# A change to a kernel

A Trainium2 kernel in raw Bass. Each change is traced through the code before it is run; then its result is given, and at the end why.

## The inputs

From the reference program:

~~~python
D_MODEL = 1024
BATCH = 1
SEQ = 128
DEPTH = 1
DEC_BATCH = 1
DEC_SEQ = 512
PAST_LEN = 128
GRID_W = 64
EPS = 1e-6
POOL_WIDTH = 256
POOL_GROUPS = 4
POOL_WINDOWS = (2, 4, 8, 16)
HYENA_WIDTH = 256
HYENA_BANDS = 16
HYENA_EMB = 1 + 2 * HYENA_BANDS
HYENA_FFN = 64
SCONV_WIDTH = 256
NA_HEADS = 8
NA_HEAD_DIM = 64
NA_WIDTH = NA_HEADS * NA_HEAD_DIM
NA_ROWS = 8
NA_COLS = 16
QBLK_COLS = 16
KBLK_COLS = 32
CTX_QBLK = 128
N_BRANCH = 4
IN_WIDTH = POOL_WIDTH + 3 * HYENA_WIDTH + 3 * SCONV_WIDTH + 3 * NA_WIDTH
MOE_GROUPS = 4
MOE_EXPERTS_PER_GROUP = 8
MOE_TOP_K = 2
MOE_D_FF = 256
kernel_name = 'hybrid_dit_step'
~~~

The reference program's inputs, by name, type and shape:

~~~text
x_prompt: float32 [1, 128, 1024]
x_sample: float32 [1, 512, 1024]
cache_k: float32 [1, 1, 128, 8, 64]
cache_v: float32 [1, 1, 128, 8, 64]
c: float32 [1, 1024]
c_ctx: float32 [1024]
w_ada: float32 [1, 1024, 6144]
b_ada: float32 [1, 6144]
norm_mix: float32 [1, 1024]
w_in: float32 [1, 1024, 3328]
w_gate: float32 [1, 1024, 4096]
b_gate: float32 [1, 4096]
pool_w: float32 [1, 4, 64, 64]
pool_scale: float32 [1, 256]
hyena_conv: float32 [1, 3, 768]
hyena_f1: float32 [1, 33, 64]
hyena_fb1: float32 [1, 64]
hyena_f2: float32 [1, 64, 64]
hyena_fb2: float32 [1, 64]
hyena_f3: float32 [1, 64, 256]
hyena_freq: float32 [1, 64]
hyena_decay: float32 [1, 256]
hyena_bias: float32 [1, 256]
sconv_w: float32 [1, 3, 256]
na_rpb: float32 [1, 8, 15, 31]
w_br_a: float32 [1, 256, 1024]
w_br_b: float32 [1, 256, 1024]
w_br_c: float32 [1, 256, 1024]
w_br_d: float32 [1, 512, 1024]
w_out: float32 [1, 1024, 1024]
norm_ffn: float32 [1, 1024]
w_route_group: float32 [1, 1024, 4]
b_route_group: float32 [1, 4]
w_route_exp: float32 [1, 4, 1024, 8]
b_route_exp: float32 [1, 4, 8]
w_e_gate: float32 [1, 4, 8, 1024, 256]
w_e_up: float32 [1, 4, 8, 1024, 256]
w_e_down: float32 [1, 4, 8, 256, 1024]
norm_final: float32 [1024]
~~~

## The kernel

This version passes the check below. Parts that the changes do not touch are left out, as marked.

~~~python
from contextlib import ExitStack
import numpy as np
import concourse.bass as bass
from concourse import mybir
F32 = mybir.dt.float32
U32 = mybir.dt.uint32
I32 = mybir.dt.int32
ALU = mybir.AluOpType
ACT = mybir.ActivationFunctionType
AX = mybir.AxisListType
P = 128
D = 1024
KD = D // P
TC, TL = 128, 512
T = TC + TL
NT = T // P
GRID_W = 64
HEADS, HD = 8, 64
NG, NE, FF = 4, 8, 256
EXPERTS = NG * NE
# ... lines 21 to 23 left out
PAD = 8
# ... lines 25 to 29 left out
RPB_PAD = 64
# ... lines 31 to 34 left out
TAB = 640
CHUNK = [[(64, 128, 1), (0, 64, 4)], [(0, 128, 1), (128, 128, 2)], [(0, 128, 2), (128, 128, 3)],
         [(0, 128, 3), (128, 64, 5)]]
CAP = 64
HD2 = D // 2
BLOCKS = -(-T // CAP)
LIST = BLOCKS * CAP
NPAIR = 2 * T
NOV = 20
FIXED, WIDE, PAIRED = 2, 8, 12
LONE = EXPERTS - PAIRED
HALFCAP = CAP // 2
# ... lines 47 to 71 left out
def pair(t):
    return [("p", t), ("pm", t), ("pn", t), ("p", t + 1)]
def layout(items):
    at, out = 0, {}
    for name, n in items:
        out[name] = (at, at + n)
        at += n
# ... lines 79 to 85 stand in the diff
             ("hyena_bias", 2), ("hyena_conv", 18), ("sconv_w", 6), ("fb1", 1), ("fb2", 1), ("freq", 1)])
def constants():
    f = np.float32
    blob = np.zeros((P, CB["_"][1]), f)
    def put(name, v):
        blob[:v.shape[0], CB[name][0]:CB[name][1]] = v
# ... lines 92 to 94 left out
    put("before", i[:, None] < i[None, :])
    dist = np.concatenate([np.abs(np.arange(TC) - TC // 2) / (TC / 2), np.abs(np.arange(TL) - TL // 2) / (TL / 2)])
    put("negdist", -dist.reshape(NT, P).T)
    put("gid", np.tile(np.arange(NG) - 64.0, (P, 1)))
# ... lines 99 to 104 stand in the diff
    for s, L in enumerate((TC, TL)):
        for side in range(2):
            t = np.arange(PAD) + side * (L - PAD)
            w = win[:, :, None]
            cnt = np.clip(t - w // 2 + w, 0, L) - np.clip(t - w // 2, 0, L)
# ... lines 110 to 116 left out
    put("place", np.tile(np.arange(2 * CAP), (P, 1)))
# ... lines 118 to 146 left out
    lists = np.full((EXPERTS, LIST), 2.0 * NPAIR, f)
# ... lines 148 to 154 left out
HALVES = {3 * i + h: (4 + i, h) for i in range(8) for h in range(2)}
def make_steps():
# ... lines 157 to 164 left out
    for b in range(len(BRANCHES)):
        for dj in range(KD):
# ... lines 167 to 176 left out
            if n == 0:
                s += [("ckT",)]
            s += [("br", b, dj)]
# ... lines 180 to 195 stand in the diff
assert len(AT) == len(STEPS)
def loads_of(step):
    k = step[0]
# ... lines 199 to 204 left out
    if k == "gate":
        n = step[1] * KD + step[2]
        early = [("ada",) + HALVES[n]] if n in HALVES else []
        return early + [("gate", step[1], step[2] // 2)]
    if k == "part":
# ... lines 210 to 216 stand in the diff
SLOTF = 2048
LAST = {}
for _s in STEPS:
# ... lines 220 to 235 left out
def build(nc, I, O):
    with ExitStack() as ctx:
        def sb(name, n, parts=P, dt=F32):
            return ctx.enter_context(nc.sbuf_tensor(name, [parts, n], dt))
        def sem(name):
            return ctx.enter_context(nc.semaphore(name))
        cb = sb("constants", CB["_"][1])
        colv = sb("colv", CV["_"][1])
# ... lines 244 to 250 stand in the diff
        a1 = small[:, 38:54].rearrange("p (k m) -> p k m", k=2)
        RA = sb("hT_region", KD * T)
        RR = sb("ring_region", (RING + HELD) * SLOTF)
        RY = sb("mixer_region", 6 * T)
        RQ = sb("qkv_region", 12 * T)
        RP = sb("padded_region", 8 * WPAD)
        RD = sb("dft_region", 8 * NBL + 2 * NBC + 6 * TL + 2 * TC)
        RB = sb("bias_region", 1792)
        RH = sb("hyena_region", 8800)
        def c_(name, parts=P):
            return cb[0:parts, CB[name][0]:CB[name][1]]
# ... lines 262 to 264 left out
        hT = RA[:, :].rearrange("p (k t) -> p k t", k=KD)
# ... lines 266 to 273 left out
        x1 = RQ[:, 4 * T:12 * T].rearrange("p (t d) -> p t d", t=NT)
# ... lines 275 to 291 left out
        merged = RD[:, 0:KD * T].rearrange("p (k t) -> p k t", k=KD)
# ... lines 293 to 301 left out
        bias = [RB[:, TAB * h:TAB * (h + 1)] if h < 2 else RH[:, TAB * (h - 2):TAB * (h - 1)] for h in range(HEADS)]
        hb = 6 * TAB
# ... lines 304 to 316 left out
        rowb = RH[:, 0:8 * D].rearrange("p (i d) -> p i d", i=8)
        h2row = RY[:, 0:2 * D].rearrange("p (i d) -> p i d", i=2)
        junk = RY[:, 2 * D:3 * D]
        pwb = ctx.enter_context(nc.sbuf_tensor("pool_w_blocks", [P, 2, P], F32))
        wA = small[:, 0:5]
# ... lines 322 to 327 stand in the diff
            nonlocal b0
# ... lines 329 to 339 stand in the diff
        fl5 = take(2 * BLOCKS)
        ovs = take(NOV * BLOCKS)
        ovr = take(2 * NOV + 1)
        ovi = sb("further_lists", 2 * NOV + 1)
        cnt = take(2)
        idx = [RB[:, EXPERTS * b:EXPERTS * (b + 1)] for b in range(2)]
        idxo = RB[:, 64:66]
# ... lines 347 to 352 stand in the diff
        keys = RB[0:EXPERTS, 768:800]
        kcol, rank, narrow, paired, opening = (RB[0:EXPERTS, 800 + i:801 + i] for i in range(5))
        expert_ids = RB[0:1, 832:864]
        cum = RB[:, 864:1056].rearrange("p (t e) -> p t e", e=EXPERTS)
        atplace = RP[:, 3 * D:3 * D + 2 * NT * 2 * CAP].rearrange("p (n j) -> p n j", j=2 * CAP)
# ... lines 358 to 397 left out
        psum_full = [sem(f"psum_full{i}") for i in range(4)]
        psum_free = [sem(f"psum_free{i}") for i in range(4)]
        ring_full = [sem(f"ring_full{i}") for i in range(RING + HELD)]
# ... lines 401 to 406 stand in the diff
        win_in, val_out, val_in = sem("window_in"), sem("values_out"), sem("values_in")
        h2_out = [sem(f"h2_out{i}") for i in range(2)]
        bias_in = [sem(f"bias_in{i}") for i in range(2)]
        x_again, kv_out, y_out = sem("x_again"), sem("kv_out"), sem("y_out")
        dve_own, act_own, pool_own = sem("dve_own"), sem("act_own"), sem("pool_own")
        (vec_done, scT_done, ssq_done, rms_done, xn_done, mod1_done, modulated, ident_in, rows_cleared, sin_in, sin_out, env_done, filt_done,
         abs_done, conv_done, u_done, hs_done, ysp_done, ya_pooled, yb_done, yc_done, padded_read, bias_ready01,
         bias_ready, exp_in, exp_out, merged_add, orow_done, mod_done, x1_done, ssq2_done, rms2_done,
         h2a_done, h2_done, gexp_in, gexp_out, mask_done, slots_done, flags_done, sel_done, list_ready) = (
            sem(n) for n in ("vec_done", "scT_done", "ssq_done", "rms_done", "xn_done", "mod1_done", "modulated", "ident_in", "rows_cleared", "sin_in",
# ... lines 417 to 421 left out
        def ps(step):
            return pair_ps[AT[step] % 4]
        def computed(eng, step):
            eng.wait_ge(psum_full[AT[step] % 4], AT[step] // 4 + 1)
        def drained(eng, step):
            eng.wait_ge(psum_free[AT[step] % 4], AT[step] // 4 + 1)
        def frees(ins, step):
            ins.then_inc(psum_free[AT[step] % 4], 1)
        def loaded(eng, name):
            slot, nth, _ = PLACE[name]
            eng.wait_ge(ring_full[slot], 16 * nth)
            return ring[slot]
        class Own:
            def __init__(self, eng, s):
                self.eng, self.s, self.n = eng, s, 0
            def put(self, ins):
                self.n += 1
                ins.then_inc(self.s, 1)
            def wait(self):
                self.eng.wait_ge(self.s, self.n)
            def link(self, ins):
                self.put(ins)
                self.wait()
# ... lines 445 to 484 left out
        def _(sp):
# ... lines 486 to 490 left out
            for name, _ in LOADS:
                at_slot, _, reader = PLACE[name]
# ... lines 493 to 511 left out
                if name == ("branch", 3, 1):
                    computed(sp, ("O", 4 * NT - 1))
                    sp.wait_ge(kv_out, 32)
                    sp.dma_start(x1[:, 0, :], I["x_prompt"][0]).then_inc(x_again, 16)
# ... lines 516 to 526 left out
            def load_down(e, s, done):
                for f in range(2):
                    src = wd[e][:, f, :] if isinstance(e, int) else wd[bass.ds(e, 1)].rearrange("a p k n -> (a p) k n")[:, f, :]
                    sp.dma_start(wsets[s][2][f], src).then_inc(done, 16)
# ... lines 531 to 537 stand in the diff
            sp.wait_ge(h2_done, NT)
            def expert_at(pos):
                return sp.value_load(expert_ids[0:1, pos:pos + 1].bitcast(I32), min_val=0, max_val=EXPERTS - 1)
            sp.wait_ge(ids_ready, 1)
# ... lines 542 to 544 left out
            before = None
            for pos in range(SETS, EXPERTS):
                e = expert_at(pos)
                sp.wait_ge(gu_full, END[pos - SETS] + 1)
                load_up(e, pos % SETS, w_full[pos % SETS])
                if pos > SETS:
                    sp.wait_ge(dn_full, END[pos - 1 - SETS] + 1)
                    load_down(before, (pos - 1) % SETS, wd_full[(pos - 1) % SETS])
                before = e
            sp.wait_ge(dn_full, END[EXPERTS - 1 - SETS] + 1)
            load_down(before, (EXPERTS - 1) % SETS, wd_full[(EXPERTS - 1) % SETS])
            n = n_further(sp)
            sp.wait_ge(dn_full, NBLK)
# ... lines 558 to 575 left out
        def _(pool):
            own = Own(pool, pool_own)
# ... lines 578 to 671 left out
            def router_weights():
                pool.dma_start(wroute[:, :, 0:NG], I["w_route_group"][0].rearrange("(k p) n -> p k n", p=P)
                               ).then_inc(route_in, 16)
                for g in range(NG):
                    pool.dma_start(wroute[:, :, NG + NE * g:NG + NE * (g + 1)],
                                   I["w_route_exp"][0, g].rearrange("(k p) n -> p k n", p=P)).then_inc(route_in, 16)
                pool.dma_start(rbias[:, 0:NG], I["b_route_group"][0].partition_broadcast(P)).then_inc(route_in, 16)
                pool.dma_start(rbias[:, NG:36], I["b_route_exp"][0].rearrange("g e -> (g e)").partition_broadcast(P)
                               ).then_inc(route_in, 16)
            for b in range(1, 4):
# ... lines 682 to 684 left out
                for dj in range(KD):
                    drained(pool, ("br", b, dj))
                    pool.tensor_tensor(merged[:, dj, :], merged[:, dj, :], gtmp, ALU.add).then_inc(merged_add, 1)
            for t in range(NT):
                k = 0 if t == 0 else 1
                pool.wait_ge(h2a_done, t + 1)
                if t == 0:
                    pool.wait_ge(rows_in, 128)
                pool.tensor_tensor(h2row[:, t % 2, :], h2row[:, t % 2, :], rowb[:, 6 + k, :], ALU.add
                                   ).then_inc(h2_done, 1)
                pool.wait_ge(h2_done, t + 1)
                for s in range(2):
# ... lines 697 to 704 stand in the diff
                pool.indirect_dma_start(xg[b], None, hid_rows, bass.IndirectOffsetOnAxis(ap=idx_ap, axis=0),
                                        bounds_check=2 * NPAIR - 1, oob_is_err=False).then_inc(xg_full[b], 16)
            def scatter(b, idx_ap):
                pool.indirect_dma_start(out_rows, bass.IndirectOffsetOnAxis(ap=idx_ap, axis=0), yg[b], None,
                                        bounds_check=2 * NPAIR - 1, oob_is_err=False).then_inc(y_sent[b], 16)
# ... lines 710 to 715 left out
            drained(pool, ("perm",))
# ... lines 717 to 761 left out
        def _(act):
            own = Own(act, act_own)
            act.dma_start(vrows[1][0:8, :], I["c_ctx"].rearrange("(r c) -> r c", c=P)).then_inc(cond_in, 16)
            act.dma_start(vrows[1][8:16, :], I["c"][0].rearrange("(r c) -> r c", c=P)).then_inc(cond_in, 16)
            def squares():
                act.wait_ge(x_in, 32)
                for t in range(NT):
                    own.put(act.activation(RA[:, D * t:D * (t + 1)], xrow[:, t, :], ACT.Square,
                                           accum_out=ssq[:, t:t + 1]))
# ... lines 771 to 786 left out
            for st in STEPS:
# ... lines 788 to 833 left out
                elif k == "pw":
                    computed(act, st)
                    j = st[1]
                    frees(act.activation(yT[:, j, :], ps(st)[:, W0:1024], ACT.Copy,
                                         scale=v_("pool_scale")[:, j:j + 1]), st)
# ... lines 839 to 848 left out
                elif k == "S":
# ... lines 850 to 853 left out
                    act.activation(s_sb[:, m % 2, 0:w], s_sb[:, m % 2, 0:w], ACT.Exp,
                                   bias=negmax[:, m % 2:m % 2 + 1], accum_out=expsum[:, m % 2:m % 2 + 1]
# ... lines 856 to 869 left out
                elif k == "gate":
                    b, dj = st[1:]
# ... lines 872 to 875 left out
                    if n >= 2:
                        drained(act, ("br", (n - 2) // KD, (n - 2) % KD))
# ... lines 878 to 895 stand in the diff
            def turned(n, u):
                act.wait_ge(xT_full, n + 1)
                if not isinstance(n, int) or n >= 2:
                    act.wait_ge(gu_full, n - 1)
                act.activation(xgT[u].rearrange("p k h b -> p (k h b)"), MX[u], ACT.Copy).then_inc(xT_free, 1)
# ... lines 901 to 927 left out
        def _(dve):
            own = Own(dve, dve_own)
            link, put = own.link, own.put
            ts, tt, stt = dve.tensor_scalar, dve.tensor_tensor, dve.scalar_tensor_tensor
# ... lines 932 to 986 left out
            def pool_mixer(j):
# ... lines 988 to 992 left out
                half = slice(64, P)
# ... lines 994 to 1020 left out
            def spread(t, h, a, b):
# ... lines 1022 to 1024 left out
                to, columns = pieces[-1]
                own.wait()
                return tt(to, columns(a), columns(b), ALU.add)
            def combine(st):
# ... lines 1029 to 1041 left out
                elif k == "pn":
                    drained(dve, ("pm", t))
                    put(spread(t, 1, right, y))
                    put(spread(t + 1, 1, left, y))
                    frees(tt(s, left, s, ALU.add), st)
                else:
# ... lines 1048 to 1053 stand in the diff
                re, im = ps(st)[0:m, 0:256], ps(st)[0:m, 512:768]
                hr, hi = hsp[0:m, 0, :], hsp[0:m, 1, :]
                t4 = [tsp[0:m, i, :] for i in range(4)]
# ... lines 1057 to 1161 left out
            for st in STEPS:
# ... lines 1163 to 1220 left out
                elif k == "p" and st[1] - 1 in PAIRS:
# ... lines 1222 to 1227 left out
                    elif t == 0:
# ... lines 1229 to 1233 left out
                        dve.memset(small[:, 54:55], 0.0).then_inc(padded_read, 1)
                elif k == "v" and st[1] == 0:
# ... lines 1236 to 1238 left out
                    tt(T4, B21, T2, ALU.subtract).then_inc(input_sums, 1)
# ... lines 1240 to 1244 left out
                elif k == "gate":
                    n = st[1] * KD + st[2]
                    if n in HALVES:
# ... lines 1248 to 1253 stand in the diff
                    drained(dve, ("part", 11, 1))
                    for kind in range(2):
                        put(dve.tensor_copy(mv[:, kind, :], col(5, kind)))
                        put(dve.tensor_copy(mv[:, 2 + kind, :], col(2, kind)))
                        put(stt(mv[:, 4 + kind, :], col(4, kind), 1.0, v_("norm_ffn"), ALU.add, ALU.mult))
                        put(dve.tensor_copy(mv[:, 6 + kind, :], col(3, kind)))
                    own.wait()
# ... lines 1261 to 1335 stand in the diff
                    frees(tt(fl5[0:32, 0:nb], ps(st)[0:32, 0:1].to_broadcast([32, nb]), c_("thr", 32), ALU.is_gt), st)
                    own.wait()
# ... lines 1338 to 1383 stand in the diff
                    frees(ins, st)
                elif k == "perm":
                    computed(dve, st)
                    put(ts(idx_pair.bitcast(U32), ps(st)[:, 2 * EXPERTS:2 * EXPERTS + PAIRED // 2], 2.0, c_("half"),
                           ALU.mult, ALU.add))
                    for b in range(2):
                        ins = ts(idx[b].bitcast(U32), ps(st)[:, EXPERTS * b:EXPERTS * (b + 1)], 2.0, c_("half"),
                                 ALU.mult, ALU.add)
                        if b == 0:
# ... lines 1393 to 1398 stand in the diff
                link(stt(cnt[0:32, 1:2], FC_PS[0:32, 0:1], -2.0, opening, ALU.add, ALU.add))
                put(dve.tensor_copy(ovr[0:1, 2 * NOV:2 * NOV + 1], FC_PS[0:1, 8:9]))
# ... lines 1401 to 1405 left out
            def list_further():
                dve.wait_ge(further_turned, 1)
                link(dve.tensor_copy(ovr[0:1, 0:2 * NOV], FL_PS[0:1, 16:16 + 2 * NOV]))
                dve.tensor_copy(ovi[0:1, :].bitcast(I32), ovr[0:1, :]).then_inc(list_ready, 1)
            def pair_slots():
                for s, sel in enumerate((selA, selB)):
                    sel3 = sel.rearrange("p t g e -> p t (g e)")
# ... lines 1413 to 1468 left out
        def _(pe):
            mm = pe.matmul
# ... lines 1471 to 1473 left out
            def turn(out, in_, n=P):
                return pe.transpose(out, in_, ident[0:n, 0:n])
# ... lines 1476 to 1506 left out
            for n, st in enumerate(STEPS):
# ... lines 1508 to 1647 left out
                elif k == "gate":
                    b, dj = st[1:]
# ... lines 1650 to 1653 left out
                elif k == "br":
                    b, dj = st[1:]
# ... lines 1656 to 1665 left out
                    for i in range(kb):
# ... lines 1667 to 1672 left out
                        else:
                            mm(p_[:, W0:W0 + TC], w[:, i % 2, at], src[:, 0:TC], start=(i == 0), stop=(i == kb - 1))
                            ins = mm(p_[:, W0 + TC:1024], w[:, i % 2, at],
                                     src[:, TC:T].rearrange("p (n r c) -> p r n c", n=4, r=GR), start=(i == 0),
                                     stop=(i == kb - 1))
# ... lines 1678 to 1722 stand in the diff
                        ins = mm(p_[:, EXPERTS * b:EXPERTS * (b + 1)],
                                 idxT[:, P * b:P * (b + 1)], perm,
# ... lines 1725 to 1732 left out
            def count_further():
                pe.wait_ge(flags_done, 1)
                mm(FC_PS[0:32, 0:1], c_("before")[0:32, 0:32], cnt[0:32, 0:1], start=True, stop=True)
                mm(FC_PS[0:1, 8:9], cnt[0:32, 0:1], c_("ones")[0:32, 0:1], start=True, stop=True).then_inc(flags_counted, 1)
            def list_further():
                nb = BLOCKS
                pe.wait_ge(sel_done, nb)
                ids = c_("blk", 32).rearrange("p (b i) -> p b i", i=2)
# ... lines 1741 to 1801 left out
            def up_of(n):
                at = BLOCK[n][0]
                if len(at) == 1:
                    pos = at[0]
# ... lines 1806 to 1810 left out
            def down_of(n):
                at = BLOCK[n][0]
                if len(at) == 1:
                    pos = at[0]
# ... lines 1815 to 1854 left out
    edge = _np.zeros(RPB_PAD, _np.float32)
# ... lines 1856 to 1864 left out
~~~

## The check

Each version is built for the chip and then run in the instruction-level simulator with its race detector on. The run must end, and the outputs must be finite and agree with the reference within bounds. A version can fail by a data race, a semaphore race, a deadlock, NaN or inf, wrong values, a read of memory that it has not written, or a refusal by the build. The simulator fills memory that was never written with NaN and refuses most reads of bytes that still belong to an earlier tile.

## Change 1, to the kernel above

~~~diff
--- before.py
+++ after.py
@@ -79,7 +79,7 @@
     out["_"] = (0, at)
     return out
 CB = layout([("ident", P), ("ones", P), ("before", P), ("negdist", NT), ("gid", NG),
-             ("eid", NE), ("slot0", EXPERTS), ("pair", 2 * NT), ("invwin", 2), ("edge", 2 * 4 * PAD),
+             ("eid", NE), ("slot0", EXPERTS), ("pair", 2 * NT), ("pairoff", 2 * NT), ("invwin", 2), ("edge", 2 * 4 * PAD),
              ("eps", 1), ("thr", BLOCKS), ("blk", 2 * BLOCKS), ("iota", NOV), ("half", 1), ("half_", 1), ("place", 2 * CAP), ("key", EXPERTS),
              ("keycol", 1), ("ranks", EXPERTS), ("fold", 2)])
 CV = layout([("b_ada", 48), ("norm_mix", 8), ("b_gate", 32), ("norm_ffn", 8), ("pool_scale", 2),
@@ -99,6 +99,7 @@
     put("eid", np.tile(np.arange(NE) - 64.0, (P, 1)))
     put("slot0", np.tile(np.arange(EXPERTS) * float(LIST), (P, 1)))
     put("pair", np.stack([s * T + t * P + i for s in range(2) for t in range(NT)], 1))
+    put("pairoff", np.stack([s * T + t * P + i for s in range(2) for t in range(NT)], 1) - 2.0 * NPAIR)
     win = np.array([[2, 8], [4, 16]])[i // 64]
     put("invwin", 1.0 / win)
     edge = np.ones((P, 2, 4, PAD))
@@ -180,16 +181,18 @@
             if att:
                 s += [("O", n)]
             n += 1
+            if (b, dj) == (3, 5):
+                s += [("shift",)]
         if b == 2:
             s += [("rows",)]
     for t in range(NT):
-        s += [("out", t)]
-        if t >= 1:
-            s += [("hT", t - 1)]
-        if t >= 2:
-            s += [("route", t - 2)]
-    s += [("hT", NT - 1), ("route", NT - 2), ("route", NT - 1)]
-    s += [("count",), ("pos",), ("ids",), ("blocks",), ("perm",)]
+        s += [("oa", t)]
+        if t:
+            s += [("hb", t - 1), ("route", t - 1)]
+        s += [("ha", t), ("ob", t)]
+        if t:
+            s += [("pos", t - 1)]
+    s += [("hb", NT - 1), ("route", NT - 1), ("early",), ("count",), ("pos", NT - 1), ("ids",), ("blocks",), ("perm",)]
     return s
 STEPS = make_steps()
 AT = {s: n for n, s in enumerate(STEPS)}
@@ -210,7 +213,7 @@
         return [("ada", step[1], step[2])]
     if k == "br":
         return [("branch", step[1], i) for i in range(BRANCHES[step[1]][2] // 2)]
-    if k == "out":
+    if k in ("oa", "ob"):
         return [("wout", i) for i in range(KD // 2)]
     return []
 RING, HELD = 4, 2
@@ -244,7 +247,7 @@
         ada = sb("ada", 48 * 2)
         mod = sb("mod", 8 * KD)
         scT = sb("scT", 16)
-        small = sb("small", 64)
+        small = sb("small", 72)
         ssq, rms, rstd = small[:, 10:15], small[:, 15:20], small[:, 20:25]
         negmax, expsum, rowmax, rsum = small[:, 25:27], small[:, 27:29], small[:, 29:31], small[:, 31:33]
         nrm = small[:, 33:37]
@@ -322,6 +325,10 @@
         wB = small[:, 5:10]
         wroute = RP[:, 0:KD * 36].rearrange("p (k n) -> p k n", k=KD)
         rbias = RP[:, 288:324]
+        wscaled = RY[:, 3072:3648].rearrange("p (i k n) -> p i k n", i=2, k=KD)
+        shifted = RY[:, 3648:3720].rearrange("p (i n) -> p i n", i=2)
+        products = RY[:, 0:576].rearrange("p (i n k) -> p i n k", i=2, k=KD)
+        shift_sums = RY[:, 576:648]
         lg = RP[:, 324:504].rearrange("p (t n) -> p t n", t=NT)
         b0 = 504
         def take(n):
@@ -329,11 +336,13 @@
             b0 += n
             return RP[:, b0 - n:b0]
         m32 = take(160).rearrange("p (t g e) -> p t g e", t=NT, g=NG)
-        selA = take(160).rearrange("p (t g e) -> p t g e", t=NT, g=NG)
-        selB = take(160).rearrange("p (t g e) -> p t g e", t=NT, g=NG)
+        sel = take(320).rearrange("p (s t g e) -> p s t g e", s=2, t=NT, g=NG)
+        selA, selB = sel[:, 0], sel[:, 1]
         posb = take(160).rearrange("p (t n) -> p t n", t=NT)
         gx = [take(20).rearrange("p (t g) -> p t g", t=NT) for _ in range(3)]
-        ex = [take(40).rearrange("p (t e) -> p t e", t=NT) for _ in range(5)]
+        ex = take(200).rearrange("p (i t e) -> p i t e", i=5, t=NT)
+        both_first = ex[:, 1:3]
+        ex = [ex[:, i] for i in range(5)]
         r5 = [take(5) for _ in range(12)]
         slotf = take(10)
         rankf = take(10)
@@ -347,6 +356,8 @@
         slotu = RB[:, 70:80]
         idsel = RB[:, 128:448].rearrange("p (n e) -> p n e", e=EXPERTS)
         ranked = RB[:, 448:608].rearrange("p (t e) -> p t e", e=EXPERTS)
+        early = RB[0:EXPERTS, 1640:1640 + 2 * CAP]
+        ssq_first, ssq_part = small[:, 55:60], small[:, 60:65]
         idxT = RB[0:EXPERTS, 1056:1568]
         idx_pair = RB[:, 608:608 + PAIRED // 2]
         perm = RB[0:EXPERTS, 736:768]
@@ -401,6 +412,7 @@
         blob_in, vecs_in, x_in, filt_in, dft_in, cache_in, bias01_in, pw_in, route_in, nfin_in = (
             sem(n) for n in ("blob_in", "vecs_in", "x_in", "filt_in", "dft_in", "cache_in", "bias01_in",
                              "pw_in", "route_in", "nfin_in"))
+        shift_ready, shift_done = sem("router_shift_products"), sem("router_shift_done")
         rows_out, rows_in, list_init, list_out, places_done, perm_done = (
             sem(n) for n in ("rows_out", "rows_in", "list_init", "list_out", "places_done", "perm_done"))
         rpb_out, cond_in, ada_summed = sem("rpb_out"), sem("cond_in"), sem("modulation_summed")
@@ -531,7 +543,7 @@
             def load_expert(e, s):
                 load_up(e, s, w_full[s])
                 load_down(e, s, wd_full[s])
-            computed(sp, ("out", NT - 1))
+            computed(sp, ("ob", NT - 1))
             for e in range(FIXED):
                 load_expert(e, RANKS.index(e))
             computed(sp, ("route", NT - 1))
@@ -697,8 +709,6 @@
                     pool.dma_start(hid_d[s * T + t * P:s * T + (t + 1) * P, :], h2row[:, t % 2, :]
                                    ).then_inc(h2_out[t % 2], 16)
             pool.dma_start(fin_n, I["norm_final"].partition_broadcast(P)).then_inc(nfin_in, 16)
-            for t in range(NT):
-                computed(pool, ("hT", t))
             hid_rows = hid_d.rearrange("n (h d) -> (n h) d", h=2)
             out_rows = out_d.rearrange("n (h d) -> (n h) d", h=2)
             def gather(b, idx_ap):
@@ -878,18 +888,26 @@
                     g = BRANCHES[b][1]
                     frees(act.activation(gate[:, n % 2, :], ps(st)[:, W0:1024], ACT.Sigmoid,
                                          bias=v_("b_gate")[:, KD * g + dj:KD * g + dj + 1]), st)
-                elif k == "out":
+                elif k == "oa":
                     t = st[1]
-                    act.wait_ge(x1_done, t + 1)
-                    own.link(act.activation(junk, x1[:, t, :], ACT.Square, accum_out=ssq[:, t:t + 1]))
-                    act.activation(rms[:, t:t + 1], ssq[:, t:t + 1], ACT.Sqrt, bias=c_("eps"), scale=1.0 / D
+                    if t == 0:
+                        act.wait_ge(rows_out, 16)
+                    act.wait_ge(x1_done, 2 * t + 1)
+                    own.link(act.activation(junk[:, 0:HD2], x1[:, t, 0:HD2], ACT.Square, accum_out=ssq_first[:, t:t + 1]))
+                    own.put(act.activation(ssq_part[:, t:t + 1], ssq_first[:, t:t + 1], ACT.Identity, bias=c_("eps"),
+                                           scale=1.0 / D))
+                elif k == "ob":
+                    t = st[1]
+                    act.wait_ge(x1_done, 2 * t + 2)
+                    own.link(act.activation(junk[:, HD2:D], x1[:, t, HD2:D], ACT.Square, accum_out=ssq[:, t:t + 1]))
+                    act.activation(rms[:, t:t + 1], ssq[:, t:t + 1], ACT.Sqrt, bias=ssq_part[:, t:t + 1], scale=1.0 / D
                                    ).then_inc(ssq2_done, 1)
-                elif k == "hT":
-                    t = st[1]
+                elif k in ("ha", "hb"):
+                    t, k0 = st[1], 4 * int(k == "hb")
                     computed(act, st)
-                    frees(act.activation(hT[:, :, P * t:P * (t + 1)],
-                                         ps(st)[:, :].rearrange("p (k t) -> p k t", k=KD), ACT.Copy), st)
-                elif k == "pos":
+                    frees(act.activation(hT[:, k0:k0 + 4, P * t:P * (t + 1)],
+                                         ps(st)[:, 0:HD2].rearrange("p (k t) -> p k t", k=4), ACT.Copy), st)
+                elif k == "perm":
                     act.wait_ge(gexp_in, 1)
                     act.activation(gx[1], gx[0], ACT.Exp)
                     act.activation(r5[4], r5[3], ACT.Exp).then_inc(gexp_out, 1)
@@ -1048,6 +1066,62 @@
                     drained(dve, ("pn", t - 1))
                     frees(spread(t, 0, left, s), st)
                 drained(dve, st)
+            def router_products():
+                mv = mod[:, :].rearrange("p (i m) -> p i m", m=KD)
+                dve.wait_ge(route_in, 16 * 7)
+                for kind in range(2):
+                    put(tt(wscaled[:, kind], wroute, mv[:, 4 + kind, :].unsqueeze(2).to_broadcast([P, KD, 36]), ALU.mult))
+                    put(tt(products[:, kind], wroute.rearrange("p k n -> p n k"),
+                           mv[:, 6 + kind, :].unsqueeze(1).to_broadcast([P, 36, KD]), ALU.mult))
+                own.wait()
+                dve.tensor_reduce(shift_sums, products.rearrange("p i n k -> p (i n) k"), AX.X, ALU.add).then_inc(shift_ready, 1)
+            def normal_rows(t):
+                dve.wait_ge(ssq2_done, t + 1)
+                link(dve.reciprocal(rstd[:, t:t + 1], rms[:, t:t + 1]))
+                stt(h2row[:, t % 2, :], x1[:, t, :], rstd[:, t:t + 1], rowb[:, 4 + min(t, 1), :], ALU.mult, ALU.mult
+                    ).then_inc(h2a_done, 1)
+            def route(t):
+                st = ("route", t)
+                one = slice(t, t + 1)
+                def first_max(vals, top, ids, scratch, out):
+                    link(dve.tensor_reduce(top, vals, AX.X, ALU.max))
+                    link(stt(scratch, vals, top, ids, ALU.is_equal, ALU.mult))
+                    link(dve.tensor_reduce(r5[11][:, one], scratch, AX.X, ALU.min))
+                    link(ts(out, ids, r5[11][:, one], None, ALU.is_equal))
+                computed(dve, st)
+                frees(stt(lg[:, t, :], ps(st)[:, 0:36], rstd[:, one], shifted[:, min(t, 1), :], ALU.mult, ALU.add), st)
+                drained(dve, st)
+                gl, el = lg[:, t, 0:NG], lg[:, t, NG:36].rearrange("p (g e) -> p g e", g=NG)
+                group = gx[2][:, t, :]
+                first_max(gl, r5[0][:, one], c_("gid"), gx[0][:, t, :], group)
+                link(tt(m32[:, t], el, group.unsqueeze(2).to_broadcast([P, NG, NE]), ALU.mult))
+                link(dve.tensor_reduce(ex[0][:, t, :], m32[:, t].rearrange("p g e -> p e g"), AX.X, ALU.add))
+                first_max(ex[0][:, t, :], r5[1][:, one], c_("eid"), ex[4][:, t, :], ex[1][:, t, :])
+                link(stt(ex[3][:, t, :], ex[1][:, t, :], -3e38, ex[0][:, t, :], ALU.mult, ALU.add))
+                first_max(ex[3][:, t, :], r5[2][:, one], c_("eid"), ex[4][:, t, :], ex[2][:, t, :])
+                link(tt(sel[:, :, t], both_first[:, :, t, :].unsqueeze(2).to_broadcast([P, 2, NG, NE]),
+                        group.unsqueeze(1).unsqueeze(3).to_broadcast([P, 2, NG, NE]), ALU.mult))
+                tt(m32[:, t], sel[:, 0, t], sel[:, 1, t], ALU.add).then_inc(mask_done, 1)
+                dve.wait_ge(mask_done, t + 1)
+                m = m32[:, t].rearrange("p g e -> p (g e)")
+                if t == 0:
+                    link(dve.tensor_copy(cum[:, 1], m))
+                elif t < NT - 1:
+                    link(tt(cum[:, t + 1], cum[:, t], m, ALU.add))
+            def lists(t):
+                st = ("pos", t)
+                computed(dve, st)
+                of_tile = sel[:, :, t].rearrange("p s g e -> p s (g e)")
+                frees(tt(ranked[:, 0:2, :], of_tile, ps(st)[:, 0:EXPERTS].unsqueeze(1).to_broadcast([P, 2, EXPERTS]),
+                         ALU.mult), st)
+                drained(dve, st)
+                link(dve.tensor_reduce(rankf.rearrange("p (s t) -> p s t", t=NT)[:, :, t], ranked[:, 0:2, :], AX.X, ALU.add))
+                for s in range(2):
+                    n = NT * s + t
+                    put(ts(atplace[:, n, :], c_("place"), rankf[:, n:n + 1], None, ALU.is_equal))
+                    put(ts(idsel[:, n, :], of_tile[:, s, :], c_("pairoff")[:, n:n + 1], None, ALU.mult))
+                own.wait()
+                dve.sem_inc(places_done, 1)
             def spectrum(kt):
                 st = ("dft", kt)
                 m = P if kt < 3 else NBC
@@ -1248,6 +1322,8 @@
                         sum_half(*HALVES[n])
                 elif k == "br":
                     merge(st[1], st[2])
+                    if st[1:] == (3, 3):
+                        router_products()
                 elif k == "rows":
                     mv = mod[:, :].rearrange("p (i m) -> p i m", m=KD)
                     drained(dve, ("part", 11, 0))
@@ -1261,75 +1337,45 @@
                     dve.sem_inc(mod_done, 1)
                     computed(dve, st)
                     frees(dve.tensor_copy(junk[0:64, 0:P], ps(st)[0:64, 0:P]), st)
-                elif k == "out":
-                    t = st[1]
-                    kind = 0 if t == 0 else 1
+                elif k == "shift":
                     computed(dve, st)
-                    if t == 0:
+                    for kind in range(2):
+                        ins = tt(shifted[:, kind, :], ps(st)[:, 36 * kind:36 * (kind + 1)], rbias, ALU.add)
+                        if kind == 0:
+                            put(ins)
+                    own.wait()
+                    frees(ins, st)
+                elif k in ("oa", "ob"):
+                    t, h = st[1], int(k == "ob")
+                    kind, half = min(t, 1), slice(HD2 * h, HD2 * (h + 1))
+                    computed(dve, st)
+                    if t == 0 and h == 0:
                         dve.wait_ge(rows_in, 128)
                         dve.wait_ge(x_again, 32)
-                        dve.wait_ge(rows_out, 16)
-                    tmp = h2row[:, t % 2, :]
-                    if t >= 2:
+                        computed(dve, ("shift",))
+                    tmp = h2row[:, t % 2, half]
+                    if t >= 2 and h == 0:
                         dve.wait_ge(h2_out[t % 2], 32 * (t // 2))
-                        computed(dve, ("hT", t - 2))
-                    frees(tt(tmp, ps(st)[:, :], rowb[:, 2 + kind, :], ALU.mult), st)
+                    frees(tt(tmp, ps(st)[:, 0:HD2], rowb[:, 2 + kind, half], ALU.mult), st)
                     drained(dve, st)
-                    tt(x1[:, t, :], x1[:, t, :], tmp, ALU.add).then_inc(x1_done, 1)
-                    dve.wait_ge(x1_done, t + 1)
-                    dve.wait_ge(ssq2_done, t + 1)
-                    link(dve.reciprocal(rstd[:, t:t + 1], rms[:, t:t + 1]))
-                    stt(tmp, x1[:, t, :], rstd[:, t:t + 1], rowb[:, 4 + kind, :], ALU.mult, ALU.mult
-                        ).then_inc(h2a_done, 1)
+                    tt(x1[:, t, half], x1[:, t, half], tmp, ALU.add).then_inc(x1_done, 1)
+                    dve.wait_ge(x1_done, 2 * t + h + 1)
+                    if (k, t) == ("ob", 0):
+                        normal_rows(0)
                 elif k == "route":
-                    t = st[1]
+                    route(st[1])
+                elif k == "pos":
+                    if st[1] == 0:
+                        put(dve.memset(idxT[:, 2 * P:4 * P], 0.0))
+                    lists(st[1])
+                    if st[1] < NT - 1:
+                        normal_rows(st[1] + 1)
+                elif k == "early":
                     computed(dve, st)
-                    dve.wait_ge(route_in, 16 * 7)
-                    frees(tt(lg[:, t, :], ps(st)[:, 0:36], rbias, ALU.add), st)
+                    frees(dve.tensor_copy(early, ps(st)[0:EXPERTS, 0:2 * CAP]), st)
+                    drained(dve, st)
                 elif k == "count":
-                    gl = lg[:, :, 0:NG]
-                    el = lg[:, :, NG:36].rearrange("p t (g e) -> p t g e", g=NG)
-                    drained(dve, ("route", NT - 1))
-                    def first_max(vals, top, n, ids, scratch, out):
-                        link(dve.tensor_reduce(top, vals, AX.X, ALU.max))
-                        link(tt(out, vals, top.unsqueeze(2).to_broadcast([P, NT, n]), ALU.is_equal))
-                        idb = ids.unsqueeze(1).to_broadcast([P, NT, n])
-                        link(tt(scratch, out, idb, ALU.mult))
-                        link(dve.tensor_reduce(r5[11], scratch, AX.X, ALU.min))
-                        link(tt(out, r5[11].unsqueeze(2).to_broadcast([P, NT, n]), idb, ALU.is_equal))
-                    first_max(gl, r5[0], NG, c_("gid"), gx[0], gx[2])
-                    link(tt(gx[0], gl, r5[0].unsqueeze(2).to_broadcast([P, NT, NG]), ALU.subtract))
-                    for t in range(NT):
-                        put(tt(m32[:, t], el[:, t], gx[2][:, t, :].unsqueeze(2).to_broadcast([P, NG, NE]), ALU.mult))
-                    own.wait()
-                    link(tt(ex[0], m32[:, :, 0, :], m32[:, :, 1, :], ALU.add))
-                    link(tt(ex[0], ex[0], m32[:, :, 2, :], ALU.add))
-                    link(tt(ex[0], ex[0], m32[:, :, 3, :], ALU.add))
-                    first_max(ex[0], r5[1], NE, c_("eid"), ex[4], ex[1])
-                    link(stt(ex[3], ex[1], -3e38, ex[0], ALU.mult, ALU.add))
-                    first_max(ex[3], r5[2], NE, c_("eid"), ex[4], ex[2])
-                    tt(r5[3], r5[2], r5[1], ALU.subtract).then_inc(gexp_in, 1)
-                    for t in range(NT):
-                        g = gx[2][:, t, :].unsqueeze(2).to_broadcast([P, NG, NE])
-                        put(tt(selA[:, t], ex[1][:, t, :].unsqueeze(1).to_broadcast([P, NG, NE]), g, ALU.mult))
-                        put(tt(selB[:, t], ex[2][:, t, :].unsqueeze(1).to_broadcast([P, NG, NE]), g, ALU.mult))
-                    own.wait()
-                    flat = "p t g e -> p (t g e)"
-                    m = m32.rearrange("p t g e -> p t (g e)")
-                    link(tt(m32.rearrange(flat), selA.rearrange(flat), selB.rearrange(flat), ALU.add))
-                    put(dve.tensor_copy(cum[:, 1], m[:, 0]))
-                    link(tt(cum[:, 2], m[:, 0], m[:, 1], ALU.add))
-                    link(tt(cum[:, 3], cum[:, 2], m[:, 2], ALU.add))
-                    link(tt(cum[:, 4], cum[:, 3], m[:, 3], ALU.add))
-                    tt(cum[:, 5], cum[:, 4], m[:, 4], ALU.add).then_inc(mask_done, 1)
-                    dve.wait_ge(gexp_out, 1)
-                    link(dve.tensor_reduce(r5[5], gx[1], AX.X, ALU.add))
-                    link(ts(r5[6], r5[4], 1.0, None, ALU.add))
-                    link(tt(r5[7], r5[5], r5[6], ALU.mult))
-                    link(dve.reciprocal(wA, r5[7]))
-                    put(tt(wB, wA, r5[4], ALU.mult))
                     computed(dve, st)
-                    put(dve.memset(idxT[:, 2 * P:4 * P], 0.0))
                     nb = BLOCKS
                     put(stt(kcol, ps(st)[0:32, 0:1], float(EXPERTS), c_("keycol", 32), ALU.mult, ALU.add))
                     put(stt(keys, ps(st)[0:32, 32:64], float(EXPERTS), c_("key", 32), ALU.mult, ALU.add))
@@ -1338,46 +1384,22 @@
                     link(ts(keys, keys, kcol, None, ALU.is_gt))
                     link(dve.tensor_reduce(rank, keys, AX.X, ALU.add))
                     ts(perm, c_("ranks", 32), rank, None, ALU.is_equal).then_inc(perm_done, 1)
-                    put(ts(narrow, rank, WIDE - 0.5, None, ALU.is_gt))
-                    put(ts(paired, rank, LONE - 0.5, None, ALU.is_gt))
-                    for s, sel in enumerate((selA, selB)):
-                        ids = c_("pair")[:, NT * s:NT * (s + 1)].unsqueeze(2).to_broadcast([P, NT, EXPERTS])
-                        to = idsel[:, NT * s:NT * (s + 1), :]
-                        sel3 = sel.rearrange("p t g e -> p t (g e)")
-                        link(ts(to, ids, -2.0 * NPAIR, None, ALU.add))
-                        put(tt(to, to, sel3, ALU.mult))
-                elif k == "pos":
-                    computed(dve, ("ids",))
-                    frees(dve.tensor_copy(expert_ids.bitcast(I32), ps(("ids",))[0:1, 0:EXPERTS]), ("ids",))
-                    drained(dve, ("ids",))
+                elif k == "ids":
+                    computed(dve, st)
+                    frees(dve.tensor_copy(expert_ids.bitcast(I32), ps(st)[0:1, 0:EXPERTS]), st)
+                    drained(dve, st)
                     dve.sem_inc(ids_ready, 1)
-                    computed(dve, st)
-                    frees(dve.tensor_copy(posb, ps(st)[:, 0:160].rearrange("p (t n) -> p t n", t=NT)), st)
-                    drained(dve, st)
-                    for s, sel in enumerate((selA, selB)):
-                        sel3 = sel.rearrange("p t g e -> p t (g e)")
-                        link(tt(ranked, sel3, posb, ALU.mult))
-                        link(dve.tensor_reduce(rankf[:, NT * s:NT * (s + 1)], ranked, AX.X, ALU.add))
-                    for n in range(2 * NT):
-                        put(ts(atplace[:, n, :], c_("place"), rankf[:, n:n + 1], None, ALU.is_equal))
-                    own.wait()
-                    dve.sem_inc(places_done, 1)
-                    drained(dve, ("count",))
-                    put(tt(fl5[0:32, 0:1], fl5[0:32, 0:1], paired, ALU.mult))
-                    put(tt(fl5[0:32, 1:2], fl5[0:32, 1:2], narrow, ALU.mult))
-                    link(tt(opening, narrow, paired, ALU.add))
-                    dve.tensor_reduce(cnt[0:32, 0:1], fl5[0:32, 0:BLOCKS], AX.X, ALU.add).then_inc(flags_done, 1)
                 elif k == "blocks":
                     computed(dve, st)
                     for b in range(2):
-                        ins = dve.tensor_copy(idxT[:, P * b:P * (b + 1)].rearrange("e (h j) -> e h j", h=2),
-                                              ps(st)[0:EXPERTS, CAP * b:CAP * (b + 1)].unsqueeze(1)
-                                              .to_broadcast([EXPERTS, 2, CAP]))
-                        put(ins)
+                        at = slice(CAP * b, CAP * (b + 1))
+                        put(tt(idxT[:, P * b:P * (b + 1)].rearrange("e (h j) -> e h j", h=2),
+                               *(x.unsqueeze(1).to_broadcast([EXPERTS, 2, CAP]) for x in
+                                 (ps(st)[0:EXPERTS, at], early[:, at])), ALU.add))
                     for b in range(2):
-                        ins = dve.tensor_copy(idxT[:, P * (2 + b):P * (3 + b)].rearrange("e (h b j) -> e h b j", h=2, b=2)
-                                              [:, :, b, :], ps(st)[0:EXPERTS, 0:HALFCAP].unsqueeze(1)
-                                              .to_broadcast([EXPERTS, 2, HALFCAP]))
+                        ins = tt(idxT[:, P * (2 + b):P * (3 + b)].rearrange("e (h b j) -> e h b j", h=2, b=2)[:, :, b, :],
+                                 *(x.unsqueeze(1).to_broadcast([EXPERTS, 2, HALFCAP]) for x in
+                                   (ps(st)[0:EXPERTS, 0:HALFCAP], early[:, 0:HALFCAP])), ALU.add)
                         if b == 0:
                             put(ins)
                     own.wait()
@@ -1393,6 +1415,21 @@
                             put(ins)
                     own.wait()
                     frees(ins, st)
+            gl = lg[:, :, 0:NG]
+            link(tt(gx[0], gl, r5[0].unsqueeze(2).to_broadcast([P, NT, NG]), ALU.subtract))
+            tt(r5[3], r5[2], r5[1], ALU.subtract).then_inc(gexp_in, 1)
+            put(ts(narrow, rank, WIDE - 0.5, None, ALU.is_gt))
+            link(ts(paired, rank, LONE - 0.5, None, ALU.is_gt))
+            put(tt(fl5[0:32, 0:1], fl5[0:32, 0:1], paired, ALU.mult))
+            put(tt(fl5[0:32, 1:2], fl5[0:32, 1:2], narrow, ALU.mult))
+            link(tt(opening, narrow, paired, ALU.add))
+            dve.tensor_reduce(cnt[0:32, 0:1], fl5[0:32, 0:BLOCKS], AX.X, ALU.add).then_inc(flags_done, 1)
+            dve.wait_ge(gexp_out, 1)
+            link(dve.tensor_reduce(r5[5], gx[1], AX.X, ALU.add))
+            link(ts(r5[6], r5[4], 1.0, None, ALU.add))
+            link(tt(r5[7], r5[5], r5[6], ALU.mult))
+            link(dve.reciprocal(wA, r5[7]))
+            link(tt(wB, wA, r5[4], ALU.mult))
             def count_further():
                 dve.wait_ge(flags_counted, 1)
                 nb = BLOCKS
@@ -1678,45 +1715,61 @@
                 elif k == "rows":
                     pe.wait_ge(mod_done, 1)
                     ins = turn(p_[0:64, 0:P], mod[:, 0:64])
-                elif k == "out":
-                    t = st[1]
+                elif k == "shift":
+                    pe.wait_ge(shift_ready, 1)
+                    ins = mm(p_[:, 0:72], c_("ones"), shift_sums, start=True, stop=True)
+                elif k in ("oa", "ob"):
+                    t, half = st[1], int(k == "ob")
                     if t == 0:
                         pe.wait_ge(merged_add, 3 * KD)
                     for kt in range(KD):
                         if kt % 2 == 0:
                             w = loaded(pe, ("wout", kt // 2)).rearrange("p (k n) -> p k n", k=2)
-                        for half in range(2):
-                            ins = mm(p_[:, 512 * half:512 * (half + 1)], merged[:, kt, P * t:P * (t + 1)],
-                                     w[:, kt % 2, 512 * half:512 * (half + 1)], start=(kt == 0), stop=(kt == KD - 1))
-                elif k == "hT":
-                    t = st[1]
-                    pe.wait_ge(h2_done, t + 1)
-                    for kt in range(KD):
-                        ins = turn(p_[:, P * kt:P * (kt + 1)], h2row[:, t % 2, P * kt:P * (kt + 1)])
+                        ins = mm(p_[:, 0:HD2], merged[:, kt, P * t:P * (t + 1)],
+                                 w[:, kt % 2, HD2 * half:HD2 * (half + 1)], start=(kt == 0), stop=(kt == KD - 1))
+                elif k in ("ha", "hb"):
+                    t, half = st[1], int(k == "hb")
+                    pe.wait_ge(x1_done, 2 * t + half + 1)
+                    for i in range(4):
+                        kt = 4 * half + i
+                        ins = turn(p_[:, P * i:P * (i + 1)], x1[:, t, P * kt:P * (kt + 1)])
                 elif k == "route":
                     t = st[1]
-                    drained(pe, ("hT", t))
-                    pe.wait_ge(route_in, 16 * 7)
+                    drained(pe, ("shift",))
                     for kt in range(KD):
-                        ins = mm(p_[:, 0:36], hT[:, kt, P * t:P * (t + 1)], wroute[:, kt, :], start=(kt == 0),
+                        if kt % 4 == 0:
+                            drained(pe, ("hb" if kt else "ha", t))
+                        ins = mm(p_[:, 0:36], hT[:, kt, P * t:P * (t + 1)], wscaled[:, min(t, 1), kt, :], start=(kt == 0),
                                  stop=(kt == KD - 1))
                 elif k == "count":
-                    pe.wait_ge(mask_done, 1)
-                    mm(p_[0:EXPERTS, 0:1], cum[:, 5], c_("ones")[:, 0:1], start=True, stop=True)
-                    ins = mm(p_[0:EXPERTS, 32:64], c_("ones")[:, 0:EXPERTS], cum[:, 5], start=True, stop=True)
+                    pe.wait_ge(mask_done, NT)
+                    total = (cum[:, NT - 1], m32[:, NT - 1].rearrange("p g e -> p (g e)"))
+                    for i in range(2):
+                        mm(p_[0:EXPERTS, 0:1], total[i], c_("ones")[:, 0:1], start=(i == 0), stop=(i == 1))
+                    for i in range(2):
+                        ins = mm(p_[0:EXPERTS, 32:64], c_("ones")[:, 0:EXPERTS], total[i], start=(i == 0), stop=(i == 1))
                 elif k == "pos":
-                    mm(p_[:, 0:160], c_("before"), m32.rearrange("p t g e -> p (t g e)"), start=True, stop=False)
-                    ins = mm(p_[:, 32:160], c_("ones"), cum[:, 1:NT].rearrange("p t e -> p (t e)"), start=False,
-                             stop=True)
+                    t = st[1]
+                    pe.wait_ge(mask_done, t + 1)
+                    ins = mm(p_[:, 0:EXPERTS], c_("before"), m32[:, t].rearrange("p g e -> p (g e)"), start=True,
+                             stop=(t == 0))
+                    if t:
+                        ins = mm(p_[:, 0:EXPERTS], c_("ones"), cum[:, t], start=False, stop=True)
+                elif k == "early":
+                    pe.wait_ge(places_done, NT - 1)
+                    for i, n in enumerate(NT * s + t for s in range(2) for t in range(NT - 1)):
+                        ins = mm(p_[0:EXPERTS, 0:2 * CAP], idsel[:, n, :], atplace[:, n, :], start=(i == 0),
+                                 stop=(i == 2 * NT - 3))
                 elif k == "ids":
                     pe.wait_ge(perm_done, 1)
                     ins = mm(p_[0:1, 0:EXPERTS], c_("blk", 32).rearrange("p (b i) -> p b i", i=2)[:, 0, 0:1], perm,
                              start=True, stop=True)
                 elif k == "blocks":
-                    pe.wait_ge(places_done, 1)
-                    for i in range(2 * NT):
-                        ins = mm(p_[0:EXPERTS, 0:2 * CAP], idsel[:, i, :], atplace[:, i, :], start=(i == 0),
-                                 stop=(i == 2 * NT - 1))
+                    pe.wait_ge(places_done, NT)
+                    drained(pe, ("early",))
+                    for s in range(2):
+                        ins = mm(p_[0:EXPERTS, 0:2 * CAP], idsel[:, NT * s + NT - 1, :], atplace[:, NT * s + NT - 1, :],
+                                 start=(s == 0), stop=(s == 1))
                 elif k == "perm":
                     drained(pe, ("blocks",))
                     for b in range(2):
~~~

### Trace

1. The diff, hunk by hunk.
   - Constants gain `pairoff`, 10 columns.
   - Steps: `out`/`hT` become `oa`, `ha`, `ob`, `hb`. `shift` follows (3,5), `pos` runs per tile, and `early` is new.
   - `wout` loads go with `oa`/`ob`. `small` grows to 72.
   - New names on RY: `wscaled` 3072:3648, `shifted` 3648:3720, `products` 0:576, `shift_sums` 576:648.
   - `sel` and `ex` become single tensors. `early` is RB 1640:1768, and the squares get small 55:65.
   - New semaphores `shift_ready`, `shift_done`. SP waits on `ob`. Pool drops its `hT` waits.
   - ACT splits squares and copies; the exponentials move to `perm`.
   - DVE gets `router_products`, `normal_rows`, `route`, `lists`, and a tail after the loop.
   - PE follows these.

2. Constants and spaces. `np.stack(..., 1)` of ten 128-vectors is [128,10], matching 2*NT. RY holds 3840 columns and `shifted` ends at 3720. RB holds 1792 and `early` ends at 1768. `ex` takes 200 = 5*40 and `sel` takes 320, so later offsets keep their values. The added columns are 10 and 8 floats, 72 bytes.

3. Are RY bytes still read when products are written? `products` covers 0:576 at merge (3,3). Branches 0 to 2 have then been consumed by earlier PE matmuls, which complete in program order by the Trainium skill's TensorE page. The storage of branch 3's source is left out. `junk` (2048:3072) holds the rows DMA source; ACT now has `act.wait_ge(rows_out, 16)` before its first square, and `products` is disjoint from it.

4. Router products. `dve.wait_ge(route_in, 16 * 7)` matches 1+4+2 DMAs of 16. The call site of `router_weights()` is left out; the printed Pool code goes straight from the branch loop to the row loop. Products [P,36,8] reduce to [P,72]. `own.wait()` precedes the reduction, and its increment meets PE's `shift_ready` 1. PE multiplies by ones into 72 columns. DVE adds `rbias`; kind 0 is covered by `own.wait()` and kind 1 by `frees(ins, st)`. PE's route does `drained(pe, ("shift",))` and DVE waits for that route, so `shifted` is complete before it is read.

5. h2row reuse. DVE's `computed(dve, ("shift",))` orders PE's read of 576:648 before tmp overwrites it. Normal rows are made at ob0, pos0, pos1, pos2, pos3, for tiles 0 to 4. oa2 waits `h2_out[0]` 32 (tile 0), oa3 waits `h2_out[1]` 32 (tile 1), oa4 waits `h2_out[0]` 64 (tile 2). Each producer stands earlier in DVE order.

6. x1 counts. oa0 gives 1, ob0 2, oa1 3, ob1 4, ob4 10. ACT waits 2t+1 and 2t+2; PE `ha` waits 2t+1 and `hb` 2t+2. These match. Transposing x1 and scaling by `rstd` afterwards gives the same logits: scale sits in `wscaled`, shift in `shifted`. The square sum is first/D+eps used as bias of the second; `own.link` on the second waits for the counted `ssq_part`.

7. Does the interleaving deadlock? ob0 on DVE waits `ssq2_done` 1; ACT needs oa0 and ha0, which need x1_done 1 and PE's ha0, both earlier. At pos0, normal_rows(1) waits 2, from ACT's ob1, which precedes pos0. At pos3 it waits 5, from ob4. No cycle appears.

8. Routing tile t. The fused `is_equal`, `mult` gives equality times a negative id; min and equality give one hot. `sel[:, :, t]` is [P,2,4,8], three free dimensions. cum[1] is m0, cum[2] adds m1, cum[4] is tiles 0 to 3. PE pos t reads cum[t] after mask_done t+1, and its link comes earlier on DVE. Count sums cum[4] and m32[4] after mask_done 5.

9. Lists. `places_done` rises to t+1. `early` waits 4 and takes n=0..3,5..8, eight matmuls with stop at i=7 = 2*NT-3. `blocks` waits 5 and takes n=4 and 9; DVE adds the saved `early`. Their sum is the old ten-term sum. `tensor_tensor` has one PSUM and one SBUF input.

10. The removed `drained(dve, ("count",))` guarded `fl5`. perm is count+4, hence the same PSUM slot; PE's perm result follows the slot's release, and DVE waits `computed` for perm before the tail. This ordering by slot reuse has its PE wait line left out. ACT's exponentials sit in its perm step and wait `gexp_in`, which DVE raises after its loop without needing ACT there.

11. `posb` no longer has a writer. The printed readers are gone; the rest of `pair_slots` is left out, though it can use `rankf`, which is still filled for all ten columns. `sel` at build level would be hidden by a loop variable at DVE function level; both such loops are removed, and the remaining one is inside `pair_slots`.

12. PE's loop is `for n, st in enumerate(STEPS)`, and the new line is `for i, n in enumerate(NT * s + t ...)`. After it n is 8, whatever the step number. If the left-out tail picks the full semaphore by n, `early` would signal index 0, and unless its step number is a multiple of four DVE would wait for ever. The signalling lines are left out, so the printed text neither closes nor proves this.

13. Pool's removed `hT` waits protected h2row reads by PE, which no longer exist. The gathers still follow `drained(pool, ("perm",))`.

14. Weighing. No printed line gives a certain fault. The one open risk is the rebound n, which would show as a hang. The riskiest new data access is tmp over `shift_sums`, closed by `computed(dve, ("shift",))`. The forecast is a pass, with a hang as the chief alternative.

Verdict before the run: it passes the check (chance of passing: 62 in 100).

### Result

The version deadlocked.

~~~text
DeadlockException: Deadlock detected!
simulate(): machine quiescent with 17 timeline(s) still parked — deadlock:
  Core 0: DVE waits for PE, PE waits for DVE.
  The program has branches, so an instruction said to be still to come may never run.
  Core 0: DVE is stuck at I-4539 (TensorCopy, kernel.py:1375): psum_full2 (Sem102) is 77 and must be >= 78. PE I-7573 (Matmu
~~~

## Trying a fix

Step 12 found it: PE's `early` loop rebinds `n` to 8. kernel.py:1375 is DVE's `early` copy, and psum_full2 stays at 77 of 78, likely because the increment went to index 0. The PE line is cut. A separate loop name is needed; no other printed PE branch rebinds `n`.

~~~diff
--- before.py
+++ after.py
@@ -1758,6 +1758,6 @@
                 elif k == "early":
                     pe.wait_ge(places_done, NT - 1)
-                    for i, n in enumerate(NT * s + t for s in range(2) for t in range(NT - 1)):
-                        ins = mm(p_[0:EXPERTS, 0:2 * CAP], idsel[:, n, :], atplace[:, n, :], start=(i == 0),
+                    for i, item in enumerate(NT * s + t for s in range(2) for t in range(NT - 1)):
+                        ins = mm(p_[0:EXPERTS, 0:2 * CAP], idsel[:, item, :], atplace[:, item, :], start=(i == 0),
                                  stop=(i == 2 * NT - 3))
                 elif k == "ids":
~~~

With `item` as the loop name, `n` keeps the step number, so the left-out signalling lines should raise psum_full2 to 78 and DVE copies `early`. The eight matmuls and their operands stay the same, and no space or count is added. The hang hid `count` through `perm` and the new tail from view; slot reuse orders `fl5`, and the `gexp_in` exchange closes. A hidden race there is the remaining risk, smaller than the likelihood of a pass. Chance of passing: 85 in 100.

The patched version passed the check.

The run confirms that keeping `n` as the step number ends the hang, and that nothing it had hidden fails the check; the patched version was not run on a chip. The patch cures the fault and gives up nothing: matmuls, operands and waits are unchanged. That the increment went to index 0 was a guess at left-out lines, marked "likely", and the pass does not show which index was raised.

## Why change 1 failed

Python gives a `for` target no scope of its own: inside `for n, st in enumerate(STEPS)`, an inner loop over `n` replaces the step number until the next turn. The failure and the repair together show that the left-out increment after the branch goes by `n`, while the reader's side goes by `AT[step] % 4` in `computed`. Before the change the printed PE branches looped over `kt`, `half`, `b` and `i`, so the two agreed.

The built program holds the wrong increment, so a chip would hang at the same wait (not run).

The trace in hindsight. Step 12 found the cause and named the consequence, an endless DVE wait. Step 14 then set it aside as "the one open risk" and forecast a pass, although it named no stronger one. The gaps that steps 3, 4, 10 and 11 noted rest on left-out lines, and none of them is what the failing run reported.

The assumption was that `n` might not matter after the branch. The printed code argued against that. PE enumerates `STEPS`, no printed PE branch uses the step number, and every PE branch printed in the diff, the new one included, leaves its last matmul or transpose in `ins` without an increment of `psum_full`. DVE's `computed` nevertheless expects one per step, in the slot `AT[step] % 4`. With `AT` built by the same enumeration, `n` is the natural index for that common signal.

Step 12's escape, a step number divisible by four, was left uncounted. The message implies 4*77 + 2 = 310, remainder 2. Steps 9 and 10 recount correctly: the stop at i=7, and `perm` four steps after `count`.

To carry over. When a branch added inside a long builder loop has its own `for` target, compare that name with the outer loop's variables. If a step index is rebound and every branch hands its last instruction to a common signal, treat a semaphore raised in the wrong slot as the leading forecast.
